# A change to a kernel

A Trainium2 kernel in Tile. Each change is traced through the code before it is run; then its result is given, and at the end why.

## The inputs

From the reference program:

~~~python
D_MODEL = 1024
BATCH = 1
SEQ = 512
DEPTH = 1
CHUNK = 64
D_MIX = D_MODEL
GROUP_W = D_MIX // 4
EPS = 1e-6
SB_HEADS = 4
SB_HEAD_DIM = GROUP_W // SB_HEADS
SB_BLOCK = 128
RG_WIDTH = GROUP_W
RG_BLOCKS = 4
RG_BLOCK_DIM = RG_WIDTH // RG_BLOCKS
RG_CONV = 4
RG_C = 8.0
HG_HEADS = 4
HG_DK = GROUP_W // HG_HEADS
HG_DV = GROUP_W // HG_HEADS
M2_HEADS = 4
M2_HEAD_DIM = GROUP_W // M2_HEADS
M2_GROUPS = 2
M2_STATE = 128
M2_CONV = 4
M2_CONV_DIM = GROUP_W + 2 * M2_GROUPS * M2_STATE
N_EXPERTS = 32
TOP_K = 4
D_FF = D_MODEL
SWIGLU_LIMIT = 7.0
SWIGLU_ALPHA = 1.702
MOE_BLOCK = 128
IN_WIDTHS = ([GROUP_W] * 3
             + [GROUP_W] * 2
             + [GROUP_W] * 4
             + [GROUP_W, M2_CONV_DIM, M2_HEADS])
D_IN = sum(IN_WIDTHS)
kernel_name = "hybrid_sb_rglru_hgrn2_ssd_moe"
_first_inputs = setup_inputs
_narrow_inputs = setup_inputs
~~~

The reference program's inputs, by name, type and shape:

~~~text
x: float32 [1, 512, 1024]
norm_mix_g: float32 [1, 1024]
w_in: float32 [1, 1024, 3332]
sb_norm_g: float32 [1, 256]
rg_conv_w: float32 [1, 4, 256]
rg_conv_b: float32 [1, 256]
rg_wa: float32 [1, 4, 64, 64]
rg_ba: float32 [1, 256]
rg_wx: float32 [1, 4, 64, 64]
rg_bx: float32 [1, 256]
rg_lambda: float32 [1, 256]
rg_norm_g: float32 [1, 256]
hg_lower_bounds: float32 [1, 256]
hg_norm_g: float32 [1, 256]
m2_conv_w: float32 [1, 4, 768]
m2_conv_b: float32 [1, 768]
m2_dt_bias: float32 [1, 4]
m2_a_log: float32 [1, 4]
m2_d: float32 [1, 4]
m2_norm_g: float32 [1, 256]
w_out: float32 [1, 1024, 1024]
norm_ffn_g: float32 [1, 1024]
router_w: float32 [1, 1024, 32]
router_b: float32 [1, 32]
moe_w_gu: float32 [1, 32, 1024, 2048]
moe_b_gu: float32 [1, 32, 2048]
moe_w_down: float32 [1, 32, 1024, 1024]
moe_b_down: float32 [1, 32, 1024]
final_norm_g: float32 [1024]
~~~

## The kernel

This version passes the check below. Parts that the changes do not touch are left out, as marked.

~~~python
import concourse.bass as bass
import concourse.tile as tile
from concourse import mybir
from concourse.bass import ds
from concourse.masks import make_identity
from concourse._compat import with_exitstack
from contextlib import ExitStack
import concourse._compat as _compat
def _quiet(msg, *args, **kwargs):
    pass
_compat.warn_once_per_call_stack = _quiet
try:
# ... lines 13 to 16 left out
FR = mybir.dt.float32r
# ... lines 18 to 21 left out
OP = mybir.AluOpType
PSUM = bass.MemoryType.PSUM
T, D, KD, NT = 512, 1024, 8, 4
EPS = 1e-6
T4, T2, S2 = 16, 6, 4
LAG = 5
AH1 = 2
K1 = 7
# ... lines 30 to 44 stand in the diff
SEQ, BIG = "LL" + 4 * "HLHLL" + 5 * "HL", 2
NSP = 3
FIN = "aaqqrAQrASQrAQrSSS"
def moe_consts(tc, a, keep, ra, early, ident, gcol, bgu, bd):
    nc = tc.nc
    cw = early[:, 0:512]
# ... lines 51 to 53 left out
    it = ra.tile([128, T], I32, name="it_i")
    nc.gpsimd.iota(it, pattern=[[1, T]], base=0, channel_multiplier=0)
    iota = c["iota"] = keep.tile([128, T], F32, name="iota")
# ... lines 57 to 65 left out
    nc.vector.scalar_tensor_tensor(pc[:, 4:5], pc[:, 4:5], 131072.0, pc[:, 3:4], op0=OP.mult, op1=OP.subtract)
    krow = c["krow"] = cw[:, 0:32]
    nc.vector.tensor_scalar(krow, iota[:, 0:32], -2.0, 0.0, op0=OP.add, op1=OP.min)
    nc.vector.scalar_tensor_tensor(krow, krow, 131072.0, iota[:, 0:32], op0=OP.mult, op1=OP.subtract)
# ... lines 70 to 73 left out
    of = c["onef"] = cw[:, 96:224]
    nc.gpsimd.memset(of, 1.0)
    tris = ra.tile([128, 128], F32, name="tris")
    nc.gpsimd.affine_select(tris, of, pattern=[[1, 128]], compare_op=OP.is_gt, fill=0.0, base=0, channel_multiplier=-1)
# ... lines 78 to 80 left out
    nc.gpsimd.tensor_copy(c["tri3"], tris[0:32, None, 0:32].to_broadcast([32, 3, 32]))
    c["rb"] = cw[:, 384:416]
    nc.sync.dma_start(c["rb"], a["router_b"].to_broadcast([128, NE]))
    c["gB"] = ra.tile([128, D], F32, name="gB")
    nc.sync.dma_start(c["gB"], a["norm_ffn_g"].to_broadcast([128, D]))
    c["rw"] = ra.tile([128, KD, NE], F32, name="rw")
    nc.sync.dma_start(c["rw"], a["router_w"][0].rearrange("(k p) e -> p k e", p=128))
    nc.gpsimd.tensor_tensor(c["rw"], c["rw"], gcol[:, :, None].to_broadcast([128, KD, NE]), op=OP.mult)
# ... lines 89 to 91 left out
    for r, n in enumerate(HCAP):
# ... lines 93 to 95 left out
    nc.gpsimd.tensor_copy(mv[:, :, :, 0], pc[:, 0:1, None].to_broadcast([128, NT, NTB]))
# ... lines 97 to 99 left out
def moe_biases(tc, a, bp, st, r_):
    nc = tc.nc
    bgu = bp.tile([96, 2048], BF, name="bgu")
    bd = bp.tile([96, D], FR, tag="yS", name="bd")
    r_["b"] = bgu, bd
    bst = [st[0:96, 0:1024], st[0:96, 1024:2048]]
    def load(f):
        src = a["moe_b_down"][0] if f == 2 else a["moe_b_gu"][0, :, 1024 * f:1024 * f + 1024]
        for s in range(3):
            nc.gpsimd.dma_start(bst[f % 2][32 * s:32 * s + 32, :], src)
    load(0)
    load(1)
    yield
    for f in range(2):
        cols = slice(1024 * f, 1024 * f + 1024)
        b = bst[f]
        nc.scalar.activation(bgu[:, cols], b, AF.Copy)
        nc.vector.tensor_tensor(b, b, bgu[:, cols], op=OP.subtract)
        yield
        nc.scalar.activation(bgu[32:64, cols], b[32:64, :], AF.Copy)
        nc.scalar.activation(bgu[64:96, cols], b[64:96, :], AF.Copy)
        nc.vector.tensor_tensor(b[64:96, :], b[64:96, :], bgu[64:96, cols], op=OP.subtract)
        yield
        nc.scalar.activation(bgu[64:96, cols], b[64:96, :], AF.Copy)
        if f == 0:
            load(2)
    yield
    nc.scalar.activation(bd, bst[0], AF.Copy)
    nc.vector.tensor_tensor(bd[64:96, :], bst[0][64:96, :], bd[64:96, :].bitcast(F32), op=OP.subtract)
    yield
def moe_chunk(nc, ring, a, reg, q, parts=1):
    w = ring.tile([128, 2048], F32, name="wch")
# ... lines 132 to 141 left out
def light_bias(nc, hp, c, sel):
    hh = hp.tile([128, 1024], F32, name="h")
    h = [hh[64 * (q % 2):64 * (q % 2) + 64, 512 * (q // 2):512 * (q // 2) + 512] for q in range(4)]
    for q in range(4):
# ... lines 146 to 158 stand in the diff
        s.order = []
        for j in range(NE + 1):
            s.order += [(j, q) for q in range(8)] if j < NE else []
            s.order += [(j - 1, q) for q in range(8, 12)] if j else []
    def upto(s, n):
        while len(s.got) < min(n, 12 * NE):
            j, q = s.order[len(s.got)]
            if j not in s.reg:
                s.reg[j] = j if j < 2 else s.nc.sync.value_load(s.rt.ordi[0:1, s.rank[j]:s.rank[j] + 1], min_val=0, max_val=NE - 1)
            s.got[j, q] = moe_chunk(s.nc, s.slots, s.a, s.reg[j], q, 2 if (j, q) == (NE - 1, 11) else 1)
    def before(s, j):
        s.upto(12 * j + 8)
    def of(s, j):
        return lambda q: s.got[j, q]
class Router:
# ... lines 174 to 181 stand in the diff
        r.ordo = tb.tile([1, 33], I32, name="ordo")
        r.eps = tb.tile([128, 1], F32, name="eps_m")
        r.nc.gpsimd.memset(r.eps, EPS)
        rt = tb
        r.ssq = rt.tile([128, NT], F32, name="ssq2")
        r.rtm = rt.tile([128, NT], F32, name="rtm")
# ... lines 188 to 194 stand in the diff
        r.mx = c["max"]
        r.mi = c["maxi"]
        r.mf = rt.tile([128, NT, 4], F32, name="mf")
        r.oh = early[:, 1024:1536].rearrange("p (i e x) -> p i e x", e=NE, x=4)
        r.ge = c["ge"]
        r.gs = rt.tile([128, NT], F32, name="gs")
        r.pm = r.lg
    def bank(r):
        return r.mp.tile([128, 512], F32, name="m")
    def rstd_a(r, o, i_, scale):
        r.nc.scalar.activation(o, i_, AF.Ln, bias=r.eps, scale=scale)
        r.nc.scalar.activation(o, o, AF.Exp, scale=-0.5)
    def rstd_b(r, o, i_, scale, tmp, eng=None):
        e = eng or r.nc.vector
        e.tensor_scalar(i_, i_, scale, EPS, op0=OP.mult, op1=OP.add)
# ... lines 210 to 212 left out
        e.tensor_tensor(o, o, tmp, op=OP.mult)
    def tile(r, i, banks=None):
        nc, c = r.nc, r.c
        h = r.acc[:, i, :]
# ... lines 217 to 223 stand in the diff
                nc.tensor.transpose(ps_[b][:, 128 * k:128 * k + 128], h[:, 512 * b + 128 * k:512 * b + 128 * k + 128], c["ident"])
        for b in range(2):
            o = hT[:, 4 * b:4 * b + 4, :].rearrange("p k n -> p (k n)")
            if b and i > 2:
                nc.vector.tensor_copy(o, ps_[b])
# ... lines 229 to 235 stand in the diff
            nc.tensor.matmul(pl[:, 0:NE], hT[:, k, :], c["rw"][:, k, :], start=k == 0, stop=k == KD - 1)
        r.rstd_a(ri, r.ssq[:, i:i + 1], 1.0 / D)
        r.rstd_b(ri, r.ssq[:, i:i + 1], 1.0 / D, r.rtm[:, i:i + 1])
        yield
        lg = r.lg[:, i, :]
        nc.vector.scalar_tensor_tensor(lg, pl[:, 0:NE], ri, c["rb"], op0=OP.mult, op1=OP.add)
# ... lines 242 to 244 left out
        nc.vector.tensor_tensor(r.oh[:, i], r.mf[:, i, None, :].to_broadcast([128, NE, 4]),
                                c["iota"][:, 0:NE, None].to_broadcast([128, NE, 4]), op=OP.is_equal)
        nc.vector.tensor_reduce(r.msk[:, i, :], r.oh[:, i], axis=mybir.AxisListType.X, op=OP.add)
        nc.vector.tensor_copy(r.mskb[:, i], r.msk[:, i, None, :].to_broadcast([128, 3, NE]))
        yield
        pq = ps_[1][:, 0:NE]
# ... lines 251 to 282 stand in the diff
        nc = r.nc
# ... lines 284 to 292 stand in the diff
        x0 = r.wk.tile([128, 1024], F32, tag="yL", name="x0")
        xp = r.wk.tile([128, KD, 128], F32, name="xp")
        for b in range(2):
            o = x0[:, 512 * b:512 * b + 512]
            if b:
                nc.vector.tensor_copy(o, r.p0[b])
            else:
                nc.scalar.activation(o, r.p0[b], AF.Copy)
        for b in range(2):
            p = r.p0[b]
# ... lines 303 to 307 left out
            else:
                nc.scalar.activation(o, p, AF.Copy)
        return xp
    def tables(r):
        nc, c, rt = r.nc, r.c, r.tb
# ... lines 313 to 323 left out
        sc = r.sc = rt.tile([96, 8], F32, name="sc")
        cnt, kc, rank = (sc[:, i:i + 1] for i in range(3))
        r.wt = r.wk.tile([128, 1024], FR, tag="aH", name="wt")
# ... lines 327 to 334 left out
        pmT = r.pmT = r.wk.tile([128, 1024], F32, tag="yH", name="pmT")[0:32, 0:T]
        nc.scalar.activation(pmT, pt[0:32, :], AF.Copy)
# ... lines 337 to 346 left out
    def more(r):
        nc, c, rt = r.nc, r.c, r.tb
        pc, iota, pk, PM, sc = c["pc"], c["iota"], r.pk, r.PM, r.sc
        cnt, kc, rank, cap, ov, nb, st, t0 = (sc[:, i:i + 1] for i in range(8))
        nc.vector.tensor_tensor(r.ge, r.mx[:, :, 0:4], r.mx[:, :, 0:1].to_broadcast([128, NT, 4]), op=OP.subtract)
# ... lines 352 to 354 left out
        nc.vector.tensor_tensor(r.ge, r.ge, r.gs[:, :, None].to_broadcast([128, NT, 4]), op=OP.mult)
        nc.vector.tensor_tensor(r.oh, r.oh, r.ge[:, :, None, :].to_broadcast([128, NT, NE, 4]), op=OP.mult)
# ... lines 357 to 361 left out
        nc.vector.tensor_tensor(r.gm[:, :, 1, :], gm, r.gm[:, :, 0, :].bitcast(F32), op=OP.subtract)
# ... lines 363 to 367 left out
        nc.vector.tensor_tensor(ov, cnt, cap, op=OP.subtract)
        nbt = rt.tile([96, 4], F32, name="nbt")
# ... lines 370 to 377 left out
        nc.vector.tensor_scalar(bm, iota[0:96, 0:32], st, None, op0=OP.subtract)
# ... lines 379 to 392 left out
        gmT = r.gmT = r.wk.tile([128, 1024], FR, tag="yL", name="gmT")[0:96, 0:T]
# ... lines 394 to 397 left out
        nc.scalar.activation(gmT, pg[0:96, :], AF.Copy)
# ... lines 399 to 405 left out
        for x in range(3, 6):
            nc.vector.tensor_copy(mv[:, :, :, x], gp)
            if x < 5:
                nc.vector.tensor_tensor(gp, gp, mv[:, :, :, x], op=OP.subtract)
# ... lines 410 to 412 left out
        nc.vector.tensor_tensor(r.posP[:, :, 32:64], p[:, 0:128].rearrange("p (i r) -> p i r", r=32),
                                ob[:, None, :].to_broadcast([128, NT, 32]), op=OP.subtract)
        yield
    def bdown(r):
        nc = r.nc
        for i in range(NT):
# ... lines 419 to 421 left out
                                 start=True, stop=True)
            for dh in range(2):
                o = r.acc[:, i, 512 * dh:512 * dh + 512]
# ... lines 425 to 431 stand in the diff
    ps = {"m": mp}
    def bank():
        return ps["m"].tile([128, 512], F32, name="m")
    def pair():
# ... lines 436 to 442 stand in the diff
            u.kind, u.col, u.n, u.base, u.halves, u.S = kind, col, n, base, False, None
            u.rep = {"H": 1, "L": 2, "B": 4}[kind]
            u.m = n * u.rep
            u.c, Unit.made = Unit.made, Unit.made + 1
            if col is not None:
                u.pos, u.mv, u.sel = posP[:, :, col:col + 1], mv[:, :, col, :], PMb[:, col:col + 1]
    H, L = list(range(1, NHV)), list(range(NHV, NE))
# ... lines 450 to 458 left out
    loads.rt, loads.rank = rt, [us[0].col for us in seq]
    seq[-1][0].halves = True
    for e in range(2):
        seq[e][0].sel = rt.sel0[:, e:e + 1]
    groups, rest = [], []
    for j, us in enumerate(seq):
# ... lines 465 to 476 left out
    tg = wk.tile([128, Unit.made + 1, 2], F32, name="tg")
    ix = wk.tile([128, len(groups) + 1], I32, name="ix")
    nc.gpsimd.memset(ix, 0)
    def onehot(u):
        u.G = wk.tile([128, NT, 128], BF, name="G", bufs=2)
        s = [128, NT, u.rep, u.n]
        nc.vector.tensor_tensor(u.G[:, :, 0:u.m].rearrange("p i (x n) -> p i x n", x=u.rep), u.pos[:, :, :, None].to_broadcast(s),
                                iota[:, None, None, u.base:u.base + u.n].to_broadcast(s), op=OP.is_equal)
# ... lines 485 to 491 left out
    def fetch(g):
# ... lines 493 to 496 left out
        rows = wk.tile([128, D], F32, name="rows", bufs=2)
        nc.gpsimd.indirect_dma_start(rows[0:m, :], None, rt.xd[:, :], bass.IndirectOffsetOnAxis(ap=ix[0:m, g:g + 1], axis=0),
                                     bounds_check=T - 1, oob_is_err=False)
        return rows, m
    def turn(g, rows, m, banks):
        u = groups[g][0][0]
        if u.kind == "H":
            xx = early.tile([128, 2, KD, 128], FR, tag="xx", name="xx")
# ... lines 505 to 513 left out
        for b in range(2):
            p = banks[b][:, 0:4 * m].rearrange("p (k n) -> p k n", n=m)
            if u.kind == "H":
                nc.scalar.activation(u.xH[:, 4 * b:4 * b + 4, :], p, AF.Copy)
            elif b:
                nc.vector.tensor_copy(xp[:, 4:8, 0:m], p)
            else:
                nc.scalar.activation(xp[:, 0:4, 0:m], p, AF.Copy)
        if u.kind == "H":
            for b in range(2):
                p = banks[b][:, 0:4 * m].rearrange("p (k n) -> p k n", n=m)
# ... lines 525 to 537 stand in the diff
                s.made.append((wh, wl))
                n -= 1
        def take(s):
            s.used += 1
            if len(s.made) < s.used:
                s.used -= 1
                s.make((10 ** 6, 0), 1)
                s.used += 1
            return s.made[s.used - 1]
    def three(ps_, xh, xl, wh, wl, start, stop):
        for z, (x, w) in enumerate(((xh, wh), (xh, wl), (xl, wh))):
            for q in range(2):
                nc.tensor.matmul(ps_[q], x, w[:, 512 * q:512 * q + 512], start=start and z == 0, stop=stop and z == 2)
    def bias(u, hh):
# ... lines 552 to 561 left out
        for q in range(4):
            nc.tensor.matmul(u.h[q], u.sel.to_broadcast([96, n]), c["bgu"][:, 512 * q:512 * q + 512], start=True, stop=False)
    def gemm1(us, chunk, k, splits, limit):
        W = chunk(k)
        last = k == KD - 1
        for u in us:
            if u.kind == "H":
                for half in range(2):
                    wh, wl = splits.take()
                    three(u.h[2 * half:2 * half + 2], u.xH[:, k, :], u.xL[:, k, :], wh, wl, False, last)
                    splits.make(limit)
# ... lines 573 to 577 left out
    def act(us):
        for u in us:
            u.av = wk.tile([128, 256], F32, name="avB") if u.kind == "B" else wk.tile([128, 1024], F32, name="av")
            do = []
            for o, hv in u.views:
                m, n = hv.shape[0], hv.shape[1] // 2
                g = s2p.tile([128, 512], F32, tag="s2", name="ag")[0:m, 0:n]
# ... lines 585 to 591 left out
    def back(us):
        for u in us:
            if u.kind == "B":
# ... lines 595 to 597 left out
                u.aT = s2p.tile([128, 512], F32, tag="s2", name="aT")[:, 0:256].rearrange("p (j q n) -> p j q n", j=2, q=4)
                nc.scalar.activation(u.aT.rearrange("p j q n -> p (j q n)"), p[:, 0:256], AF.Copy)
# ... lines 600 to 602 left out
            for b, p in enumerate(ps_):
# ... lines 604 to 606 left out
            if u.kind == "H":
                aH = wk.tile([128, KD, 128], FR, name="aH")
                aL = wk.tile([128, KD, 128], FR, name="aL")
                u.aH, u.aL = aH[:, :, 0:m], aL[:, :, 0:m]
                pv = [p[:, 0:4 * m].rearrange("p (k n) -> p k n", n=m) for p in ps_]
                for b in range(2):
                    nc.scalar.activation(u.aH[:, 4 * b:4 * b + 4, :], pv[b], AF.Copy)
                for b in range(2):
                    nc.vector.tensor_tensor(u.aL[:, 4 * b:4 * b + 4, :], pv[b], u.aH[:, 4 * b:4 * b + 4, :].bitcast(F32), op=OP.subtract)
            else:
                u.aT = wk.tile([128, 4, 2, 64], F32, name="aTL")
                nc.scalar.activation(u.aT.rearrange("p k g n -> p (k g n)"), ps_[0], AF.Copy)
    def gemm2(us, chunk, f, splits, limit):
        for u in us:
            if f == (1 if u.kind == "B" else 0):
                u.y = [pair()[:, 0:512]] if u.kind == "B" else [bank()[0:u.m, :] for _ in range(2 if u.kind == "H" else 1)]
            if u.kind == "H":
                wh, wl = splits.take()
                three(u.y, u.aH[:, f, :], u.aL[:, f, :], wh, wl, f == 0, f == KD - 1)
                splits.make(limit)
            elif u.kind == "B":
                if f % 2:
                    for j in range(2):
                        W = down_tile(chunk, f - 1 + j)
# ... lines 631 to 634 left out
            else:
                W = down_tile(chunk, f)
# ... lines 637 to 640 left out
    def yout(us):
        for u in us[::-1]:
            if u.kind == "H":
                n = u.n
                u.yH = wk.tile([128, 2, 512], FR, name="yH")[0:n]
                u.yL = wk.tile([128, 2, 512], FR, name="yL")[0:n]
                for j in range(2):
                    nc.scalar.activation(u.yH[:, j, :], u.y[j], AF.Copy, scale=u.gate[0:n, :])
                for j in range(2):
                    nc.vector.scalar_tensor_tensor(u.yL[:, j, :], u.y[j], u.gate[0:n, :], u.yH[:, j, :].bitcast(F32), op0=OP.mult, op1=OP.subtract)
                continue
            ny[0] += 1
            u.yS = (bp if ny[0] % 2 else wk).tile([128, 2, 512], FR, tag="yS", name="yS")
            y = u.y[0]
            if u.halves:
                nc.scalar.activation(u.yS[:, 0, :], y, AF.Copy, scale=u.gate)
                nc.vector.scalar_tensor_tensor(u.yS[:, 1, :], y, u.gate, u.yS[:, 0, :].bitcast(F32), op0=OP.mult, op1=OP.subtract)
# ... lines 658 to 662 left out
            for dh, s_, o_ in parts:
                nc.scalar.activation(u.yS[s_, dh, :], y[s_, :], AF.Copy, scale=u.gate[s_, :])
            for dh, s_, o_ in parts:
                nc.vector.scalar_tensor_tensor(u.yS[o_, dh, :], y[s_, :], u.gate[s_, :], u.yS[s_, dh, :].bitcast(F32), op0=OP.mult, op1=OP.subtract)
    def hot(us):
        for u in us:
            if u.S is None:
                u.S = wk.tile([128, T], FR, name="S", bufs=3)[0:u.m]
                nc.vector.tensor_scalar(u.S, iota[0:u.m, :], u.tok[0:u.m, :], None, op0=OP.is_equal)
    def add(us, i, cols=slice(0, D)):
        hh = pair()
        for dh in range(2):
# ... lines 675 to 677 left out
            for u in us:
# ... lines 679 to 681 left out
                elif u.halves:
                    r_ = slice(64 * dh, 64 * dh + 64)
                    todo += [(Si[r_, :], u.yS[r_, 0, :]), (Si[r_, :], u.yS[r_, 1, :])]
                else:
                    todo.append((Si, u.yS[:, dh, :]))
            for z, (s, y) in enumerate(todo):
                nc.tensor.matmul(hh[:, 512 * dh:512 * dh + 512], s, y, start=z == 0, stop=z == len(todo) - 1)
        o = acc[:, i, cols]
        nc.vector.tensor_tensor(o, o, hh[:, cols], op=OP.add)
    splits = Splits([loads.of(j) for j, us in enumerate(seq) if us[0].kind == "H"])
    heavy = [j for j, us in enumerate(seq) if us[0].kind == "H"]
    where = {}
    for g, us in enumerate(groups):
# ... lines 695 to 701 left out
    def prepare():
# ... lines 703 to 705 left out
        if g not in hots:
            for u, _ in groups[g]:
                onehot(u)
            hots.add(g)
        elif g < 2 or g - 2 in turned:
            for u, _ in groups[g]:
# ... lines 712 to 721 left out
    def steps(*gens):
        for g in gens:
            yield from g
    def run(g, n=1000):
        for _ in range(n):
            if next(g, "end") == "end":
                return
    loads.before(1)
    xp = rt.places0()
    for e in range(2):
        seq[e][0].xT = xp[:, :, 64 * e:64 * e + 64]
    first = steps(rt.tables(), rt.more())
# ... lines 734 to 736 left out
            yield
            ids(seq[e][0])
            yield
    pending = []
# ... lines 741 to 746 stand in the diff
            ps["m"] = ctx.enter_context(tc.tile_pool(name="m2", bufs=2, space=PSUM, side="right"))
        if j >= 1:
            loads.before(j + 1)
        if j == 0:
            u.views, u.h = [(0, rt.h0[0])], rt.h0[1]
# ... lines 752 to 758 left out
        after = heavy.index(j - 1) if j and seq[j - 1][0].kind == "H" else None
        for k in range(KD):
            gemm1(us, loads.of(j), k, splits, (hi, 16))
# ... lines 762 to 778 left out
            if kind == "L" and j > 1:
                if k == 3:
                    hot(pending)
                if after is not None and k > 4:
                    splits.make((after, 24), 1)
# ... lines 784 to 797 left out
        if j == 1:
            bd = rt.bdown()
        for f in range(KD):
            if pk == "H" and len(prev) == 1 and pending and f < NT:
                add(pending, f)
            gemm2(prev, loads.of(j - 1), f, splits, limit)
# ... lines 804 to 811 left out
            if pk == "L" and j + 1 < N and seq[j + 1][0].kind == "H" and f > 4:
                splits.make((heavy.index(j + 1), 16), 1)
# ... lines 814 to 820 left out
    for f in range(KD):
        gemm2(seq[-1], loads.of(N - 1), f, splits, None)
# ... lines 823 to 825 left out
    def final(order):
        fB = sp.tile([128, 2048], F32, tag="w", name="fB")[:, 0:D]
        nc.scalar.dma_start(fB, a["final_norm_g"].rearrange("(o d) -> o d", o=1).to_broadcast([128, D]))
# ... lines 829 to 831 left out
        def rstd(i):
            v, w, b, ri, t_ = cols[i]
            b = b if i in apart else rt.eps
            nc.scalar.activation(ri, w, AF.Ln, bias=b, scale=1.0 / D)
            nc.scalar.activation(ri, ri, AF.Exp, scale=-0.5)
            nc.gpsimd.tensor_scalar(w, w, 1.0 / D, b, op0=OP.mult, op1=OP.add)
            nc.gpsimd.tensor_tensor(t_, ri, w, op=OP.mult)
            nc.gpsimd.tensor_tensor(t_, t_, ri, op=OP.mult)
            nc.gpsimd.tensor_scalar(t_, t_, -0.5, 1.5, op0=OP.mult, op1=OP.add)
            nc.gpsimd.tensor_tensor(ri, ri, t_, op=OP.mult)
        fo = [wk.tile([128, D], F32, tag=x, name="fo") for x in ("aH", "aL", "yH", "yL")]
        apart = set()
        def square(i, s_):
            o = sp.tile([128, 2048], F32, tag="w", name="fsq")[:, s_]
            first = s_.stop < D
            nc.scalar.activation(o, acc[:, i, s_], AF.Square, accum_out=cols[i][0 if first else 1])
            if first:
                apart.add(i)
                nc.gpsimd.tensor_scalar(cols[i][2], cols[i][0], 1.0 / D, EPS, op0=OP.mult, op1=OP.add)
        def scale(i, s_):
            nc.vector.scalar_tensor_tensor(fo[i][:, s_], acc[:, i, s_], cols[i][3], fB[:, s_], op0=OP.mult, op1=OP.mult)
            nc.sync.dma_start(out[0, 128 * i:128 * i + 128, s_], fo[i][:, s_])
        do = {"a": lambda i, s_: add(seq[-1], i, s_), "q": square, "r": lambda i, s_: rstd(i), "s": scale}
# ... lines 855 to 862 left out
    nblk = nc.values_load(rt.ordo[0:1, 32:33], min_val=0, max_val=32)
    with tc.If(nblk > 0):
        with tc.For_i(0, nblk, 1) as b, tc.manual_schedule():
            u = Unit("H", None, 128)
            u.c = Unit.made - 1
# ... lines 868 to 900 left out
def tile_kernel(ctx, tc, a, out):
    nc = tc.nc
    idp = ctx.enter_context(tc.tile_pool(name="idp", bufs=1))
    mp_es = ctx.enter_context(ExitStack())
    mp = mp_es.enter_context(tc.tile_pool(name="mp", bufs=4, space=PSUM, side="right"))
# ... lines 906 to 910 left out
    const = br_es.enter_context(tc.tile_pool(name="const", bufs=1))
# ... lines 912 to 921 left out
    def mbank():
        return mp.tile([128, 512], F32, name="m")
# ... lines 924 to 939 left out
    for _ in range(3):
# ... lines 941 to 976 left out
    ssq = const.tile([128, NT], F32, name="ssq")
    rst = const.tile([128, NT], F32, name="rst")
# ... lines 979 to 984 left out
    for i in range(NT):
        scr = prep.tile([128, D], F32, name="scr", bufs=2)
        ri = rst[:, i:i + 1]
        nc.scalar.activation(scr, xin[:, i, :], AF.Square, accum_out=ssq[:, i:i + 1])
        nc.scalar.activation(ri, ssq[:, i:i + 1], AF.Ln, bias=eps_t, scale=1.0 / D)
        nc.scalar.activation(ri, ri, AF.Exp, scale=-0.5)
# ... lines 991 to 1003 left out
    class Item:
        def __init__(s, block, j, evac, tok=None):
            s.block, s.j, s.evac, s.tok = block, j, evac, tok
            s.last = j == (1 if tok is None else 3)
# ... lines 1008 to 1060 left out
        for _ in range(n):
            next(filler, None)
    raw = {}
    def to_raw(name, sl, scale=None):
# ... lines 1065 to 1140 left out
        for lv in (0, 1, 2, 3, 4):
# ... lines 1142 to 1172 left out
    def a_z(u):
        i, hp, W = u["i"], u["hp"], u["W"]
# ... lines 1175 to 1187 left out
    def a_keep(u):
        W = u["W"]
# ... lines 1190 to 1196 left out
    def a_scan(u):
        for hh in range(2):
            r_ = lambda t_: t_[:, hh, :u["W"]][:, ::-1]
# ... lines 1200 to 1220 left out
    def side(g, n=1):
        for _ in range(n):
            if next(g, "end") == "end":
                return
    def emit(order, gens, rest=True):
        for x in order:
            side(gens[x])
        if rest:
            for g in gens.values():
                side(g, 1000)
    mHL = [[mixtp.tile([128, 4, T], FR, name=f"m{x}") for x in "HL"], None]
    def m_(x, k):
        return mHL[k // 4][x][:, k % 4, :]
    def bt(name):
        return mixtp.tile([128, 4, T], F32, tag="mcd", bufs=2, name=name)
    def norm_out(os, mats, cnt, gname, k0, gates=None, bank=mbank):
        sqs = []
        for o in os:
            sqs.append(t2("sq"))
            nc.scalar.activation(sqs[-1], o, AF.Square)
        yield
        for j, o in enumerate(os):
            if not (mats == "all" and j):
                p = bank()
                if mats == "all":
                    for q, sq in enumerate(sqs):
# ... lines 1247 to 1251 left out
                nc.scalar.activation(rr, p, AF.Ln, bias=eps_t, scale=1.0 / cnt)
                nc.scalar.activation(rr, rr, AF.Exp, scale=-0.5)
# ... lines 1254 to 1257 left out
            nc.scalar.activation(m_(0, k0 + j), m, AF.Copy)
            nc.vector.tensor_tensor(m_(1, k0 + j), m, m_(0, k0 + j).bitcast(F32), op=OP.subtract)
# ... lines 1260 to 1263 left out
    nc.vector.tensor_tensor(lb[:, 0, :], lbx, lbx, op=OP.subtract)
# ... lines 1265 to 1267 left out
    nc.vector.tensor_tensor(lb[:, 0, :], lb[:, 0, :], lb[:, 0, :], op=OP.subtract)
# ... lines 1269 to 1271 left out
    csT = mixp.tile([36, T], FR, name="csT")
    nc.gpsimd.memset(csT.bitcast(F32), 0.0)
    sel4 = mixp.tile([36, 4], FR, name="sel4")
    nc.vector.tensor_tensor(sel4, ident[0:36, 0:4], ident[0:36, 32:36], op=OP.add)
    def d_small():
# ... lines 1277 to 1293 left out
        nc.vector.scalar_tensor_tensor(da.rearrange("p (i h) -> p i h", h=4), dt.rearrange("p (i h) -> p i h", h=4), -1.0,
                                       nA[:, None, :].to_broadcast([128, NT, 4]), op0=OP.mult, op1=OP.mult)
# ... lines 1296 to 1302 left out
        nc.vector.tensor_tensor(rem, tot, cs, op=OP.subtract)
# ... lines 1304 to 1311 left out
        nc.vector.tensor_tensor(csT[32:36, :], p[:4, :], csT[0:4, :].bitcast(F32), op=OP.subtract)
# ... lines 1313 to 1336 left out
    def c_dec(lv):
        cG = r_["cG"]
        ex = t2("ex").rearrange("p (i b) -> p i b", i=2)
        ey = t2("ey").rearrange("p (i b) -> p i b", i=2)
        if lv == 0:
            ev = lambda t_: t_.rearrange("p i (b two) -> p i b two", two=2)
            nc.scalar.activation(ex, ev(cG)[:, :, :, 1], AF.Exp)
            nc.scalar.activation(ey, ev(cG)[:, :, :, 1], AF.Exp, scale=-1.0)
        else:
            m = 1 << lv
# ... lines 1347 to 1353 stand in the diff
    def c_qk(lv):
        ex, ey = exy.pop(lv)
        cq, ck, K = raw["cq"], raw["cf"], r_["K"][lv % 2]
        if lv == 0:
            ev = lambda t_: t_.rearrange("p i (b two) -> p i b two", two=2)
            Q = qs[lv] = t4("qb")
# ... lines 1360 to 1363 left out
        else:
            m = 1 << lv
            bl = lambda t_: t_.rearrange("p i (b j) -> p (i b) j", j=2 * m)
            xv = ex.rearrange("p i (b j) -> p (i b) j", j=m)
            nc.vector.tensor_tensor(xv, bl(cq)[:, :, m:], xv, op=OP.mult)
            qs[lv] = ex
            nc.vector.tensor_tensor(bl(K)[:, :, :m], bl(ck)[:, :, :m], ey.rearrange("p i (b j) -> p (i b) j", j=m), op=OP.mult)
    def b_all():
        bx, lam = raw["bx"], raw["lam"]
        b0, b1 = bt("b0"), bt("b1")
        brr, big, bth, mu = b0[:, 0:2, :], b0[:, 2:4, :], b1[:, 0:2, :], b1[:, 2:4, :]
        for j in range(2):
            for x, (o, bn) in enumerate(((brr, "rg_ba"), (big, "rg_bx"))):
                p = mbank()
                nc.tensor.matmul(p, wab[:, 2 * x + j, :], bx[:, j, :], start=True, stop=True)
                nc.scalar.activation(o[:, j, :], p, AF.Sigmoid, bias=col(bn, j))
# ... lines 1380 to 1386 stand in the diff
        nc.scalar.preload_act_table_set("natural_log_exp_and_others")
# ... lines 1388 to 1404 stand in the diff
    r_, exy, qs = {}, {}, {}
    def c_prep():
        cf, cq = raw["cf"], raw["cq"]
# ... lines 1408 to 1410 left out
        cG = r_["cG"] = t4("cG")
# ... lines 1412 to 1424 left out
        r_["K"] = [t4("kb") for _ in range(2)]
        nc.gpsimd.memset(r_["K"][1], 0.0)
# ... lines 1427 to 1429 left out
    def a_out():
        va = raw["va"].rearrange("p i (b c) -> p (i b) c", b=2)
        oA = r_["oA"] = t4("oA")
        for hp in range(2):
            p = pbank()
            for j in range(NT):
                for hh in range(2):
                    h = 2 * hp + hh
                    nc.tensor.matmul(p[64 * hh:64 * hh + 64, 128 * j:], va[:, j, 64 * h:64 * h + 64],
                                     ablk(h, j, 0, T - 128 * j), start=j == 0, stop=j == NT - 1)
            nc.scalar.activation(oA[:, hp, :], p, AF.Copy)
        del p
        yield
    def n_a():
        yield from norm_out([r_["oA"][:, 0, :], r_["oA"][:, 1, :]], "all", 256, "sb_norm_g", 0)
# ... lines 1445 to 1449 left out
    emit(ORDA, {"z": each(a_z), "e": each(a_evac), "k": each(a_keep), "s": each(a_scan), "x": each(a_exp), "t": each(a_tr),
                "f": filler, "D": sD, "R": rc, "C": c_prep(), "b": sB, "O": a_out(), "n": nA}, False)
    cG, cq, ck = r_["cG"], raw["cq"], raw["cf"]
    vi = raw["vi"].rearrange("p i (b c) -> p (i b) c", b=2)
    sc = [t4(f"sc{hh}").rearrange("p a (x t) -> p a x t", t=128) for hh in range(2)]
    def c_mm(lv):
        out_ = []
        n = 64 if lv else 128
        K, Q = r_["K"][lv % 2], qs.pop(lv)
        for cp in range(2):
            for hh in range(2):
# ... lines 1461 to 1463 left out
                for c2 in range(2):
                    for ti in range(2):
                        c = 2 * cp + c2
                        for o, w in {5: ((0, 32), (64, 32)), 6: ((0, 64),)}.get(lv, ((0, 128),)):
                            qo = o // 2 if n == 64 else 0
                            qn = w if lv > 4 else n
# ... lines 1470 to 1473 left out
    def c_post(lv, out_):
        m = 1 << lv
        for dst, pv in out_:
            if lv == 0:
                nc.vector.tensor_tensor(dst, pv, lvm[0][:, None, :].to_broadcast([128, 4, 128]), op=OP.mult)
            elif lv <= 4:
                mk = lvm[lv].rearrange("p (b j) -> p b j", j=2 * m)[:, None, :, m:].to_broadcast([128, 4, 64 // m, m])
                nc.vector.copy_predicated(dst.rearrange("p x (b j) -> p x b j", j=2 * m)[:, :, :, m:], mk,
                                          pv.rearrange("p x (b j) -> p x b j", j=m))
            elif lv == 5:
                nc.scalar.activation(dst[0:32, :, 32:64], pv[0:32, :, 0:32], AF.Copy)
                nc.scalar.activation(dst[64:96, :, 96:128], pv[64:96, :, 32:64], AF.Copy)
            else:
                nc.scalar.activation(dst[0:64, :, 64:128], pv[0:64, :, :], AF.Copy)
    LT = []
    LO = lambda h, j, lo, n: LT[4][:, 256 * h + lo:256 * h + lo + n] if j == 2 else LT[h][:, AO[j] + lo:AO[j] + lo + n]
    def d_decay(h):
        pr = mbank()
        nc.tensor.matmul(pr, sel4[:, h:h + 1].to_broadcast([36, 128]), csT, start=True, stop=True)
        yield
        for j in range(NT):
            nc.vector.tensor_scalar(LO(h, j, 0, 128), pr[:, 128 * j:128 * j + 128], cs[:, 4 * j + h:4 * j + h + 1], 0.0,
                                    op0=OP.subtract, op1=OP.min)
# ... lines 1497 to 1511 left out
    b4 = lambda t_: t_.rearrange("p i (c j) -> p (i c) j", j=128)
    outs = []
    def step(f, *lvs):
# ... lines 1515 to 1522 stand in the diff
    fill(100)
    proj_es.close()
    ring = ctx.enter_context(tc.tile_pool(name="ring", bufs=RING, side="right"))
    s2p = ctx.enter_context(tc.tile_pool(name="s2p", bufs=S2, side="right"))
    wx = [br_es.enter_context(tc.tile_pool(name="wx", bufs=1))]
    nwo = []
    won = []
    for k in range(0, KD, 2):
        w = ring.tile([128, 2048], F32, name="wch")
# ... lines 1532 to 1534 left out
    for _ in range(3):
        w = ring.tile([128, 2048], F32, name="wch")
        LT.extend((w[:, 0:1024], w[:, 1024:2048]))
    hg = ring.tile([128, 2048], F32, name="wch")
    bp = ctx.enter_context(tc.tile_pool(name="bp", bufs=1, side="right"))
# ... lines 1540 to 1546 left out
    def c_end():
        eG = r_["qh"] = t4("eG")
        nc.scalar.activation(eG, cG, AF.Exp)
        dl_ = r_["dl"] = t4("dd")
        nc.vector.tensor_tensor(b4(dl_), b4(cG)[:, :, 127:128].to_broadcast([128, 8, 128]), b4(cG), op=OP.subtract)
        yield
        nc.scalar.activation(dl_, dl_, AF.Exp)
        nc.vector.tensor_copy(gl, eG.rearrange("p i (c j) -> p i c j", j=128)[:, :, :, 127])
        nc.vector.tensor_tensor(eG, eG, cq, op=OP.mult)
# ... lines 1556 to 1562 stand in the diff
                keep.append(ring.tile([128, 2048], FR, tag="wch", name="wos"))
            woH, woL = (keep[-1][:, 1024 * c2 + 512 * x:1024 * c2 + 512 * x + 512] for x in range(2))
        else:
            nwo.append(n)
            if len(nwo) % 3 == 0 and wx:
                woH, woL = (wx[0].tile([128, 512], FR, name=f"wx{x}") for x in "HL")
            else:
                woH, woL = (s2p.tile([128, 512], FR, tag="s2", name=f"wo{x}") for x in "HL")
        w = won[n][:, 512 * c2:512 * c2 + 512]
        nc.scalar.activation(woH, w, AF.Copy)
        nc.vector.tensor_tensor(woL, w, woH.bitcast(F32), op=OP.subtract)
        return woH, woL
    def wo_mm(p, i, k, c2, woH, woL):
        for q, (x, ww) in enumerate(((0, woH), (0, woL), (1, woH))):
# ... lines 1577 to 1597 left out
    def d_score(g, j):
        n = T - 128 * j
# ... lines 1600 to 1602 left out
    def d_loop():
        pscore = d_score(0, 0)
        for i2 in range(2):
# ... lines 1606 to 1610 left out
            nc.vector.tensor_tensor(xd[:, 2 * i2:2 * i2 + 2].rearrange("p i h c -> p (i h) c"),
                                    p.rearrange("p (x c) -> p x c", c=64),
                                    dt[:, 8 * i2:8 * i2 + 8][:, :, None].to_broadcast([128, 8, 64]), op=OP.mult)
        gj = [(g, j) for g in range(2) for j in range(NT)]
        for x, (g, j) in enumerate(gj):
            n = T - 128 * j
# ... lines 1617 to 1635 left out
    def c_state():
        oC = r_["oC"] = [pbank(), pbank()]
        dl_, qh = r_["dl"], r_["qh"]
        for c in range(NT):
            t0 = 128 * c
            if c < NT - 1:
# ... lines 1642 to 1645 left out
                nc.scalar.activation(kn, pt[:, 0:256], AF.Copy)
# ... lines 1647 to 1658 left out
            if c < NT - 1:
# ... lines 1660 to 1665 left out
                for ti in range(2):
                    if c == 0:
                        nc.vector.tensor_copy(st[:, ti, :], pu[:, 64 * ti:64 * ti + 64])
                    else:
                        nc.vector.scalar_tensor_tensor(st[:, ti, :], st[:, ti, :], gl[:, ti, c:c + 1],
# ... lines 1671 to 1677 stand in the diff
    pa = [[mbank() for _ in range(2)] for _ in range(2)]
    th0 = wo_steps(pa, 0)
# ... lines 1680 to 1686 stand in the diff
    br_es.close()
    wx.clear()
    hp = ctx.enter_context(tc.tile_pool(name="hp", bufs=2, space=PSUM))
# ... lines 1690 to 1704 stand in the diff
    def residual(p, i):
        for c2 in range(2):
            o = acc[:, i, 512 * c2:512 * c2 + 512]
            nc.vector.tensor_tensor(o, o, p[c2], op=OP.add)
        yield
    def router():
        et = early.tile([128, 2048], F32, tag="xx", name="early")
        r_["mc"] = moe_consts(tc, a, tb, ra, et, ident, gcol, bgu, bd)
# ... lines 1713 to 1719 stand in the diff
        loads.upto(n)
# ... lines 1721 to 1728 stand in the diff
        yield
    gens = {"w": wo_steps(pb, 2, lambda n: min(LAG, 3 + 2 * ((n + 2) // 4))), "k": router(), "i": residual(pa[0], 0),
            "j": residual(pa[1], 1), "h": residual(pb[0], 2), "r": last(),
# ... lines 1732 to 1739 stand in the diff
        "moe_b_down", "final_norm_g"]
def kernel(**inputs):
    import numpy as _np
    import concourse.bacc as _bacc
# ... lines 1744 to 1750 left out
    out = nc.dram_tensor("out_0_dram", (1, T, D), F32, kind="ExternalOutput").ap()
# ... lines 1752 to 1755 left out
~~~

## The check

Each version is built for the chip and then run in the instruction-level simulator with its race detector on. The run must end, and the outputs must be finite and agree with the reference within bounds. A version can fail by a data race, a semaphore race, a deadlock, NaN or inf, wrong values, a read of memory that it has not written, or a refusal by the build. The simulator fills memory that was never written with NaN and refuses most reads of bytes that still belong to an earlier tile. Tile gives a tile its slot at its first write; tiles of one tag take their slots in the order in which the code first writes them, while other ready work may be reordered; a deadlock over slots is found when the kernel is built.

## Change 1, to the kernel above

~~~diff
--- before.py
+++ after.py
@@ -30,15 +30,15 @@
 DP = [2, 3, 1]
 ORDA = 'RzzeksxzefRfftffkesfkxsfztfexfftfzCkfsCzefxDkfffestxCkzffDsxtfezksDffxffDDffebtkCsxffDtfftfDCfOffbb'
 ORD0 = 'uvcnfpcfnvupfcufvfvpunffnbcfffpufnfbf'
-ORD1 = 'lcxpvcluelldblllelpmddbcepddssssddbsddss'
+ORD1 = 'lcxpvcluelldblllelpmddbcepddssmssmddmbsmddmssm'
 ORD2 = 'wnwnwnwwnonowwowowwo'
-ORD3 = 'wwwwiwwwkpwjpwwqwpqwwwqpppwwhpwgwqqawapwwqawwqraaabbbgybbbgg'
+ORD3 = 'wwwwiwwwkpwjpwwqwpqwwwqpppwwhpwgwqqawapwwqawwqrgybbaagbbbg'
 PAR = [("sb_norm_g", 2), ("rg_conv_w", 8), ("rg_conv_b", 2), ("rg_ba", 2), ("rg_bx", 2),
        ("rg_lambda", 2), ("rg_norm_g", 2), ("hg_lower_bounds", 2), ("hg_norm_g", 2), ("m2_conv_w", 24),
        ("m2_conv_b", 6), ("m2_norm_g", 2), ("norm_ffn_g", 8)]
 NE = 32
 LIMIT = 7.0
-RING, MORE, THIRD = 8, 2, 1
+RING, MORE, ONCE = 8, 3, 2
 NTB = 64
 HCAP, BASE, LCAP = (128, 120, 104, 104, 96, 96, 88, 80, 80, 72, 72, 72, 72), 32, 64
 NHV = len(HCAP)
@@ -146,13 +146,14 @@
         nc.tensor.matmul(h[q], sel.to_broadcast([96, 64]), c["bgu"][:, 512 * q:512 * q + 512], start=True, stop=False)
     return hh, h
 class Slots:
-    def __init__(s, ring, more):
-        s.ring, s.more, s.third, s.n = ring, more, None, 0
+    def __init__(s, ring, more, once):
+        s.ring, s.more, s.once, s.n = ring, more, once, 0
     def tile(s, *args, **kw):
-        n = s.n % (MORE + RING + THIRD) - MORE
+        n = s.n
         s.n += 1
-        pool = s.more if n < 0 else s.third if 0 <= n - (RING - 1) < THIRD else s.ring
-        return pool.tile(*args, **kw)
+        if MORE <= n < MORE + ONCE:
+            return s.once.tile(*args, **kw)
+        return (s.more if (n if n < MORE else n - ONCE) % (MORE + RING) < MORE else s.ring).tile(*args, **kw)
 class Loads:
     def __init__(s, nc, slots, a):
         s.nc, s.slots, s.a, s.rt, s.got, s.reg = nc, slots, a, None, {}, {}
@@ -174,8 +175,7 @@
     def __init__(r, tc, a, acc, mp, tb, ra, c, hg, early, xd):
         r.hg, r.xd = hg, xd
         r.tc, r.nc, r.a, r.acc, r.mp, r.tb, r.ra, r.c = tc, tc.nc, a, acc, mp, tb, ra, c
-        r.xnH = ra.tile([128, NT, D], FR, name="xnH")
-        r.xnL = ra.tile([128, NT, D], FR, name="xnL")
+        r.junk = ra.tile([128, D], F32, name="junk")
         r.posP = tb.tile([128, NT, NTB], F32, name="posP")
         r.PMb = tb.tile([96, NTB], BF, name="PMb")
         r.ordi = tb.tile([1, 32], I32, name="ordi")
@@ -188,7 +188,7 @@
         r.rst = rt.tile([128, NT], F32, name="rst2")
         r.sel0 = rt.tile([96, 2], BF, name="sel0")
         r.nc.vector.tensor_scalar(r.sel0, c["iota"][0:96, 0:2], c["pc"][0:96, 3:4], None, op0=OP.is_equal)
-        r.G0 = ra.tile([128, NT, 128], FR, name="G0")
+        r.G0 = ra.tile([128, NT, 128], F32, name="G0")
         misc = early[:, 512:1024]
         r.lg, r.msk = (misc[:, 128 * x:128 * x + 128].rearrange("p (i e) -> p i e", e=NE) for x in range(2))
         r.mskb = misc[:, 256:448].bitcast(BF).rearrange("p (i s e) -> p i s e", s=3, e=NE)
@@ -217,7 +217,6 @@
         hT = r.ra.tile([128, KD, 128], F32, name="hT")
         hg = r.hg[:, 1024 * (i % 2):1024 * (i % 2) + 1024]
         ri = r.rst[:, i:i + 1]
-        xh = r.xnH[:, i, :]
         ps_ = banks or [r.bank(), r.bank()]
         for b in range(2):
             for k in range(4):
@@ -229,7 +228,7 @@
             else:
                 nc.scalar.activation(o, ps_[b], AF.Copy)
         nc.vector.tensor_tensor(hg, h, c["gB"], op=OP.mult)
-        nc.scalar.activation(xh, h, AF.Square, accum_out=r.ssq[:, i:i + 1])
+        nc.scalar.activation(r.junk, h, AF.Square, accum_out=r.ssq[:, i:i + 1])
         yield
         pl = ps_[0]
         for k in range(KD):
@@ -251,32 +250,16 @@
         for j in range(i + 1):
             nc.tensor.matmul(pq, c["trib"] if j == i else c["oneb"], r.mskb[:, j, 0, :],
                              start=j == 0, stop=j == i)
-        if i < NT - 2:
-            nc.scalar.activation(hg, hg, AF.Copy, scale=ri)
-            r.store(i)
-            nc.scalar.activation(xh, hg, AF.Copy)
-        else:
-            nc.scalar.activation(xh, hg, AF.Copy, scale=ri)
+        nc.scalar.activation(hg, hg, AF.Copy, scale=ri)
+        r.store(i)
         yield
         pm = r.pm[:, i, :]
         nc.vector.scalar_tensor_tensor(pm, pq, 1.0, r.msk[:, i, :], op0=OP.add, op1=OP.mult)
         nc.vector.tensor_tensor(r.G0[:, i, :].rearrange("p (e n) -> p e n", e=2),
                                 c["iota"][:, None, 1:65].to_broadcast([128, 2, 64]),
                                 pm[:, 0:2, None].to_broadcast([128, 2, 64]), op=OP.is_equal)
-        yield
-        r.low(i)
         nc.vector.tensor_scalar(pm, pm, -1.0, None, op0=OP.add)
         yield
-    def low(r, i):
-        nc = r.nc
-        xl, xh = r.xnL[:, i, :], r.xnH[:, i, :].bitcast(F32)
-        hg = r.hg[:, 1024 * (i % 2):1024 * (i % 2) + 1024]
-        if i < NT - 2:
-            nc.vector.tensor_tensor(xl, hg, xh, op=OP.subtract)
-        else:
-            nc.vector.scalar_tensor_tensor(xl, hg, r.rst[:, i:i + 1], xh, op0=OP.mult, op1=OP.subtract)
-            nc.scalar.activation(hg, hg, AF.Copy, scale=r.rst[:, i:i + 1])
-            r.store(i)
     def store(r, i):
         r.nc.gpsimd.dma_start(r.xd[128 * i:128 * i + 128, :], r.hg[:, 1024 * (i % 2):1024 * (i % 2) + 1024])
     def gather0(r):
@@ -284,9 +267,8 @@
         r.p0 = [r.bank(), r.bank()]
         for i in range(NT):
             for b in range(2):
-                for q, x in enumerate((r.xnH, r.xnL)):
-                    nc.tensor.matmul(r.p0[b], r.G0[:, i, :], x[:, i, 512 * b:512 * b + 512],
-                                     start=i == 0 and q == 0, stop=i == NT - 1 and q == 1)
+                o = 1024 * (i % 2) + 512 * b
+                nc.tensor.matmul(r.p0[b], r.G0[:, i, :], r.hg[:, o:o + 512], start=i == 0, stop=i == NT - 1)
             yield
     def places0(r):
         nc = r.nc
@@ -425,7 +407,7 @@
                 nc.vector.tensor_tensor(o, o, ps_[dh], op=OP.add)
             yield
 @with_exitstack
-def moe(ctx, tc, a, out, acc, c, loads, rt, mp, mp_es, hp, s2p, bp, early):
+def moe(ctx, tc, a, out, acc, c, loads, rt, mp, mp_es, hp, s2p, bp, early, once_es):
     nc = tc.nc
     ident, iota, mv = c["ident"], c["iota"], c["mv"]
     posP, PMb = rt.posP, rt.PMb
@@ -436,7 +418,7 @@
         return hp.tile([128, 1024], F32, name="h")
     rt.bank = bank
     wk = rt.wk = ctx.enter_context(tc.tile_pool(name="wk", bufs=1))
-    sp = ctx.enter_context(tc.tile_pool(name="sp", bufs=NSP))
+    sp = None
     class Unit:
         made = 0
         def __init__(u, kind, col, n, base=0):
@@ -525,13 +507,13 @@
                 nc.vector.tensor_tensor(u.xL[:, 4 * b:4 * b + 4, :], p, u.xH[:, 4 * b:4 * b + 4, :].bitcast(F32), op=OP.subtract)
     class Splits:
         def __init__(s, chunks):
-            s.chunks, s.made, s.used = chunks, [], 0
+            s.chunks, s.made, s.used, s.pool = chunks, [], 0, sp
         def make(s, limit, n=NSP):
             while len(s.made) < min(s.used + NSP, 24 * limit[0] + limit[1]) and n:
                 x, f = divmod(len(s.made), 24)
                 q, f = (f // 2, f % 2) if f < 16 else (8 + (f - 16) // 2, f % 2)
                 w = s.chunks[x](q)[:, 1024 * f:1024 * f + 1024]
-                w2 = sp.tile([128, 2048], FR, tag="w", name="w2")
+                w2 = s.pool.tile([128, 2048], FR, tag="w", name="w2")
                 wh, wl = w2[:, 0:1024], w2[:, 1024:2048]
                 nc.scalar.activation(wh, w, AF.Copy)
                 nc.vector.tensor_tensor(wl, w, wh.bitcast(F32), op=OP.subtract)
@@ -741,6 +723,9 @@
     for j, us in enumerate(seq):
         u = us[0]
         kind = u.kind
+        if j == 1:
+            once_es.close()
+            sp = splits.pool = ctx.enter_context(tc.tile_pool(name="sp", bufs=NSP))
         if j == 2:
             mp_es.close()
             hL = ctx.enter_context(tc.tile_pool(name="hL", bufs=1, space=PSUM, side="right"))
@@ -1347,7 +1332,7 @@
             bl = lambda t_: t_.rearrange("p i (b j) -> p (i b) j", j=2 * m)
             dd = t4("dd")
             G_ = bl(cG)
-            nc.vector.tensor_tensor(bl(dd), G_, G_[:, :, m - 1:m].to_broadcast([128, T // m, 2 * m]), op=OP.subtract)
+            (nc.gpsimd if lv in DP else nc.vector).tensor_tensor(bl(dd), G_, G_[:, :, m - 1:m].to_broadcast([128, T // m, 2 * m]), op=OP.subtract)
             nc.scalar.activation(ex.rearrange("p i (b j) -> p (i b) j", j=m), bl(dd)[:, :, m:], AF.Exp)
             nc.scalar.activation(ey.rearrange("p i (b j) -> p (i b) j", j=m), bl(dd)[:, :, :m], AF.Exp, scale=-1.0)
         exy[lv] = ex, ey
@@ -1380,7 +1365,7 @@
         for j in range(2):
             nc.scalar.activation(bth[:, j, :], brr[:, j, :], AF.Tanh, scale=lam[:, 2, j:j + 1])
         nc.scalar.preload_act_table_set("natural_log_exp_and_others")
-        nc.vector.tensor_tensor(big, big, bx, op=OP.mult)
+        nc.gpsimd.tensor_tensor(big, big, bx, op=OP.mult)
         yield
         bg = raw["bg"]
         nc.scalar.activation(bg, bg, AF.Gelu_apprx_tanh)
@@ -1388,17 +1373,17 @@
         yield
         for j in range(2):
             nc.scalar.activation(brr[:, j, :], brr[:, j, :], AF.Exp, scale=lam[:, 1, j:j + 1])
-        nc.scalar.activation(mu, brr, AF.Square)
+        nc.gpsimd.tensor_tensor(mu, brr, brr, op=OP.mult)
         yield
         nc.vector.scalar_tensor_tensor(bth, mu, 1.0, bth, op0=OP.add, op1=OP.mult)
         nc.scalar.activation(bth, bth, AF.Sqrt)
         nc.scalar.preload_act_table_set("natural_log_exp_and_others")
         nc.vector.memset(bth[:, :, 0:1], 1.0)
-        nc.vector.tensor_tensor(big, big, bth, op=OP.mult)
+        nc.gpsimd.tensor_tensor(big, big, bth, op=OP.mult)
         yield
         for j in range(2):
             nc.vector.tensor_tensor_scan(bth[:, j, :], brr[:, j, :], big[:, j, :], 0.0, op0=OP.mult, op1=OP.add)
-        nc.vector.tensor_tensor(bth, bth, bg, op=OP.mult)
+        nc.gpsimd.tensor_tensor(bth, bth, bg, op=OP.mult)
         yield
         yield from norm_out([bth[:, 0, :], bth[:, 1, :]], "all", 256, "rg_norm_g", 2)
     sD, rc, sB = d_small(), rg_const(), b_all()
@@ -1515,8 +1500,6 @@
         for lv in lvs:
             f(lv)
             yield
-    def step1(g):
-        yield next(g)
     cgen = {"c": step(lambda lv: outs.append(c_mm(lv)), *range(7)), "p": step(lambda lv: c_post(lv, outs.pop()), *range(7)),
             "u": step(c_qk, *range(1, 7)), "v": step(c_dec, *range(2, 7))}
     emit(ORD0, {**cgen, "f": filler, "n": nA, "b": sB}, False)
@@ -1556,7 +1539,6 @@
         yield
         nc.vector.tensor_tensor(dl_, dl_, ck, op=OP.mult)
         yield
-    bias_ = moe_biases(tc, a, bp, hg, r_)
     def wo_half(n, c2, keep):
         if keep is not None:
             if c2 == 0:
@@ -1671,7 +1653,7 @@
                                                        pu[:, 64 * ti:64 * ti + 64], op0=OP.mult, op1=OP.add)
                 yield
     emit(ORD1, {"x": xc_silu(), **cgen, "n": nA, "e": c_end(), "l": sL, "d": d_loop(), "s": c_state(), "b": sB,
-                "m": step1(bias_)})
+                "m": moe_biases(tc, a, bp, hg, r_)})
     bgu, bd = r_["b"]
     oC = r_["oC"]
     mHL[1] = [mixtp.tile([128, 4, T], FR, tag="mcd", bufs=2, name=f"m{x}2") for x in "HL"]
@@ -1680,7 +1662,7 @@
     nC = norm_out(oC, blk64, 64, "hg_norm_g", 4, gates=[cg[:, 0, :], cg[:, 1, :]], bank=pbank)
     nD = norm_out(oD, ones, 128, "m2_norm_g", 6, bank=pbank)
     for x in ORD2:
-        side({"n": nC, "o": nD, "w": th0, "m": bias_}[x])
+        side({"n": nC, "o": nD, "w": th0}[x])
     side(nC, 100)
     side(nD, 100)
     ps_es.close()
@@ -1690,15 +1672,14 @@
     accp = ctx.enter_context(tc.tile_pool(name="accp", bufs=1, side="right"))
     tb = ctx.enter_context(tc.tile_pool(name="tb", bufs=1, side="right"))
     early = ctx.enter_context(tc.tile_pool(name="early", bufs=1, side="right"))
-    slots = Slots(ring, ctx.enter_context(tc.tile_pool(name="more", bufs=MORE, side="right")))
+    more = ctx.enter_context(tc.tile_pool(name="more", bufs=MORE, side="right"))
+    once_es = ctx.enter_context(ExitStack())
+    slots = Slots(ring, more, once_es.enter_context(tc.tile_pool(name="once", bufs=ONCE, side="right")))
     loads = Loads(nc, slots, a)
     ra = ra_es.enter_context(tc.tile_pool(name="ra", bufs=1, side="right"))
     acc = accp.tile([128, NT, D], F32, name="acc")
     for i in range(NT):
         nc.sync.dma_start(acc[:, i, :], a["x"][0, 128 * i:128 * (i + 1), :])
-    for _ in range(8):
-        side(th0)
-        side(bias_)
     side(th0, 100)
     hh_ = [hp.tile([128, 1024], F32, name="h") for _ in range(2)]
     pb = [[h_[:, 0:512], h_[:, 512:1024]] for h_ in hh_]
@@ -1713,7 +1694,7 @@
         rt = r_["rt"] = Router(tc, a, acc, mp, tb, ra, r_["mc"], hg, et, xdr)
         for x, i in (("p", 0), ("q", 1), ("a", 2)):
             gens[x] = rt.tile(i)
-        chunks(MORE)
+        chunks(MORE + ONCE)
         gens["g"] = rt.gather0()
         yield
     def chunks(n):
@@ -1721,8 +1702,9 @@
     def last():
         side(gens["w"], 100)
         mix_es.close()
-        chunks(MORE + RING - 1)
-        gens["b"] = r_["rt"].tile(3)
+        chunks(MORE + ONCE + RING - 1)
+        h3 = hp.tile([128, 1024], F32, name="h")
+        gens["b"] = r_["rt"].tile(3, [h3[:, 0:512], h3[:, 512:1024]])
         yield from residual(pb[1], 3)
     def bias0():
         r_["rt"].h0 = light_bias(nc, hp, r_["mc"], r_["rt"].sel0[:, 0:1])
@@ -1732,8 +1714,7 @@
             "y": bias0()}
     emit(ORD3, gens)
     ra_es.close()
-    slots.third = ctx.enter_context(tc.tile_pool(name="third", bufs=THIRD, side="right"))
-    moe(tc, a, out, acc, r_["mc"], loads, r_["rt"], mp, mp_es, hp, s2p, bp, early)
+    moe(tc, a, out, acc, r_["mc"], loads, r_["rt"], mp, mp_es, hp, s2p, bp, early, once_es)
 _INS = ["x", "norm_mix_g", "w_in", "sb_norm_g", "rg_conv_w", "rg_conv_b", "rg_wa", "rg_ba", "rg_wx", "rg_bx",
         "rg_lambda", "rg_norm_g", "hg_lower_bounds", "hg_norm_g", "m2_conv_w", "m2_conv_b", "m2_dt_bias", "m2_a_log",
         "m2_d", "m2_norm_g", "w_out", "norm_ffn_g", "router_w", "router_b", "moe_w_gu", "moe_b_gu", "moe_w_down",
~~~

### Trace

**Step 1. The hunks in order.**
- Constants: `ORD1` gains six `m`, `ORD3` is reordered; `MORE` goes 2→3, `THIRD` goes away, `ONCE = 2` is new.
- `Slots`: new choice among `more`, `once`, `ring`.
- `Router`: `xnH`/`xnL` are replaced by `junk`; `G0` becomes F32; `low` is gone; every tile scales `hg` in place and stores it.
- `gather0`: one fp32 matmul per (i, b), reading `r.hg` half `i % 2`.
- `moe`: `sp` starts as `None` and opens at `j == 1`, after `once_es.close()`; `Splits` uses `s.pool`.
- `c_dec`, `b_all`: five elementwise ops move to GpSimd.
- `moe_biases` runs wholly in ORD1; `step1` and the `side(bias_)` calls go away.
- `last`: chunk count changes; tile 3 takes an `hp` tile `h3`.

**Step 2. Does each gather trip read the right half of `hg`?** Visible segments of `tile(i)`: (1) transposes, `hg = h*gB`, square; (2) logits matmul and rstd; (3) mask; (4) rank matmul, scale `hg`, store; (5) `pm`, `G0`, `-1`. Walking ORD3 from `k`: `p w j p w w q w p q w w w q p p p w w h p w g`. By the first `g`, tile 0 has had more than five turns, so `hg` half 0 is scaled and `G0[:,0]` written. Gather trip 0 reads columns 0:1024. Next `w q q a`: q4 scales half 1, q5 writes `G0[:,1]`, and only then does a1 overwrite half 0, after trip 0 in trace order.

Continuing: `w a p w w q a w w q r g`: trip 1 reads half 1, with tile 3 not begun. Then `y b b`: b1 overwrites half 1, after trip 1. `a a` are a4 and a5: half 0 scaled for tile 2. `g` is trip 2, reading half 0. `b b b` are b3 to b5; the last `g` is trip 3 on half 1. Each trip lies between its producer and the next overwrite, and Tile orders those read/write hazards, the DMA store included. Lines 242 to 244 are unseen; an extra yield there would shift segments, but the five turns each of `a` and `b` in `ORD3` fit the visible yields.

**Step 3. Is the generator table filled in time?** `p`, `q`, `a`, `g` are set in the router's first segment, at `k`, before the first `p`. `b` is set in `last`, at `r`, before b1. `yield from residual(pb[1], 3)` adds into `acc[:, 3]` in the same turn. Residuals `i`, `j`, `h` precede p1, q1, a1.

**Step 4. PSUM banks.** `mp` has 4 slots, `hp` 2 slots of two banks: eight in all. `pa` holds four `m`; residual 0 frees two for tile 0, residual 1 two for tile 1. `p0` is first written at g1, after p5 read tile 0's `pq`, so it can take those two. Tile 2 at a1 comes after q5, which released tile 1's. Tile 3 starts at b1 with tile 2 still open (a4 comes later), so `mp` would have no slot; hence `h3`.

Does `h3` block? Both `hp` slots go to `hh_`. `pb[0]` is released by `h`, `pb[1]` by `r`. `y` writes the bias tile first, then b1 writes `h3`, although `h3` was named earlier; a slot is given at first write, so each finds a freed one. `h3` is last read at b5, so later `pair()` calls can use its slot while the bias tile stays held. No cycle.

**Step 5. Accumulation of `p0`.** Each `p0[b]` is its own bank; start is at i=0, stop at i=3. Other matmuls between trips go to other tiles, thus other banks. The Trainium skill's PSUM page says a first matmul clears bits over its own 2 KiB bank only, so no other group's start disturbs the open sum. `places0` reads after trip 3, since `emit` drains all generators.

**Step 6. Values.** Formerly hi and lo halves were gathered in float32r; now a one-hot F32 matrix selects F32 rows. The router already multiplies F32 `hT` by F32 `rw`, so the operand form is in use. `G0` is fully written, 128 columns per tile, before its trip. `junk` is only an output of the square; `accum_out` is unchanged. The stored rows are `hg*ri`, as before.

**Step 7. Slots.** n=0,1,2 go to `more`; 3,4 to `once`; n=5: (5−2)%11=3, `ring`, through n=12 (value 10); n=13 gives 0, `more`; n=16 gives 3, `ring`. `chunks(5)` in the router thus touches no ring slot. `last` asks for 3+2+7=12, n=0..11, of which seven are ring: one slot stays for `hg`, itself a ring tile. n=12 wants that slot; it is asked for by `loads.before(1)` after all gather trips and store(3) are traced. n=13 waits for chunk 0, read by gemm1 of j=0; nothing earlier in that chain needs chunk 13. No cycle shows.

**Step 8. Closing `once`.** Its chunks are (0,3) and (0,4), up-projection pieces read by gemm1 of j=0, k=3,4. The close comes at the top of j=1, after those reads. On the right side the order is `more`, `once`, `ra`; `ra_es.close()` comes before `moe`, so `once` is on top. `wk` and `sp` open on the other side.

**Step 9. Is `sp` used while `None`?** `SEQ` begins "LL" then "H", so the first heavy unit is j=2. The visible early `make` needs `seq[j+1]` heavy, so j=1 at the earliest, after the pool opens. A `make` at j=0 would index chunks of expert slot 2, not loaded by `before(1)` (its 20 chunks are all of slots 0 and 1). The omitted lines 762 to 778 and 784 to 797 cannot be checked directly. `splits.pool` is set together with `sp`; `final` reads the rebound `sp`.

**Step 10. Space.** Router phase: `more`+`once` 40 KiB against 16, `ra` loses 32 and gains 4: net −4. Start of moe: 40 against 16+8+24=48. From j=1: 24+24=48, equal to 16+8+24. No growth anywhere.

**Step 11. GpSimd operands.** `dd`, `cG`, `big`, `bx`, `mu`, `brr`, `bth`, `bg` are used as SBUF tiles; `b0`/`b1` come from `mixtp`, the PSUM results having passed through `activation`. `DP=[2,3,1]` sends levels 1 to 3 over. The GpSimd page warns about cores reading partitions another core wrote; these are same-partition ops, and Tile orders them anyway. The scan stays on VectorE and waits for `big`.

**Step 12. Biases.** `moe_biases` has seven yields and ORD1 has seven `m`; draining finishes it. `hg` is next written at p1 and q1, much later. `bgu` is complete before `light_bias`; ORD2 has no `m`, and the dropped `step1` and `bias_` have no visible use left.

**Step 13. Weighing.** No fault remains on the printed lines. The riskiest new access is `r.hg[:, o:o + 512]`, a two-half buffer shared by four tiles; the order `g` before `a`, `rg` before `bb`, `aag`, `bbbg` in `ORD3` closes it. Residual risk lies in unseen lines around the splits and the tail loop. The forecast is a pass.

Verdict before the run: it passes the check (chance of passing: 87 in 100).

### Result

The version passed the check. It also gave the right result on a Trainium2 chip.

## Why change 1 passed

A near version deadlocked:

~~~text
DeadlockException: Deadlock detected!
Tile m_2815 (needed by I-2820, InstMatmult from kernel.py::223) is waiting for a slot of tag 'm' (without tag= or offset=, a tile's tag is its name) of pool 'mp' (bufs=4); all of that tag's slots are held by m_2726, m_2727, m_2742, m_2814.
Tile wch_2878 (needed by I-2879, InstDMACopy from kernel.py::134) is waiting for a slot of tag 'wch' (without tag= or offset=, a tile's tag is its name) of pool 'ring' (bufs=8); all of that tag's slots are held by wch_1824, wch_2790, wch_2792, wch_2794, wch_2796, wch_2798, wch_2800, wch_2802.
If the tiles on a line above must be live at the same time, raise bufs= for their tag or give some of them another tag.
[cut]
~~~

From that version to this one:

~~~diff
--- before.py
+++ after.py
@@ -1704,5 +1704,6 @@
         mix_es.close()
         chunks(MORE + ONCE + RING - 1)
-        gens["b"] = r_["rt"].tile(3)
+        h3 = hp.tile([128, 1024], F32, name="h")
+        gens["b"] = r_["rt"].tile(3, [h3[:, 0:512], h3[:, 512:1024]])
         yield from residual(pb[1], 3)
     def bias0():
~~~

The place most likely to break is PSUM space when tile 3 starts. The first `g` comes before the first `a` in the old `ORD3` as in the new, so the two `r.p0` banks stay live until `places0`, which needs trip 3 and therefore tile 3's `G0`. What is new is that `b` starts after only three `a` turns, so tile 2 still needs `ps_[1]` for `pq`. In the old `ORD3`, all six `a` turns, past the read of `pq`, preceded the first `b`; that protected `tile(3)` there.

`mp` has four slots. The line `gens["b"] = r_["rt"].tile(3, [h3[:, 0:512], h3[:, 512:1024]])` moves tile 3 into an `hp` slot, freed by the residuals.

The near version took both banks from `mp`. Its message shows `m_2815`, needed by the transpose I-2820, waiting on m_2726, m_2727, m_2742 and m_2814. Likely these are the `p0` pair, tile 2's second bank and tile 3's own first bank; the message does not name them. `wch_2878` then waits behind wch_1824, likely `hg`, which tile 3 still uses. The slot rule comes from the code's `bufs=4` and the message. Why tile 2's remaining work did not run first is not shown, as the message is cut.

The trace in hindsight. The forecast was right. Step 4 decided it: it names the `mp` shortage and the `h3` line that avoids it. One statement there is false: "so `mp` would have no slot". By the message tile 3's first bank, likely m_2814, did hold a slot; the second, m_2815, found none. So one was free and two were needed. Step 7's count is borne out: seven wch tiles plus wch_1824 fill the eight `ring` slots. Step 13 ranked the shared `hg` as riskiest, whereas the near version broke on the banks. Steps 2 and 9 rested partly on left-out lines (242 to 244, 762 to 778, 784 to 797); the pass settles those doubts for the simulator, and the chip result was also right.

To carry over. When an interleaving string is reordered around a long PSUM accumulation that opens before its last producer starts, count the banks live at that producer's first write, including half-finished neighbours, and check which pool its banks come from.
